# A change to a kernel

A Trainium2 kernel in raw Bass. Each change is traced through the code before it is run; then its result is given, and at the end why.

## The inputs

From the reference program:

~~~python
D_MODEL = 1024
BATCH = 1
SEQ = 256
DEPTH = 2
HEAD_DIM = 64
FOX_HEADS = 8
SB_HEADS = 8
DIFF_HEADS = 4
DIFF_VDIM = 2 * HEAD_DIM
FOX_WIDTH = FOX_HEADS * HEAD_DIM
SB_WIDTH = SB_HEADS * HEAD_DIM
DIFF_QK_WIDTH = DIFF_HEADS * 2 * HEAD_DIM
DIFF_V_WIDTH = DIFF_HEADS * DIFF_VDIM
BRANCH_WIDTH = 512
N_BRANCHES = 3
Q_BLOCK = 128
FFN_DIM = 3584
N_EXPERTS = 8
TOP_K = 2
RMS_EPS = 1e-6
ALIBI_MAX_BIAS = 8.0
N_DENSE = (DEPTH + 1) // 2
N_MOE = DEPTH // 2
SPLIT_SIZES = (FOX_WIDTH, FOX_WIDTH, FOX_WIDTH, FOX_HEADS,
               SB_WIDTH, SB_WIDTH, SB_WIDTH,
               DIFF_QK_WIDTH, DIFF_QK_WIDTH, DIFF_V_WIDTH,
               N_BRANCHES * D_MODEL)
IN_DIM = sum(SPLIT_SIZES)
kernel_name = 'hybrid_fox_stickbreak_diffattn_moe_block'
_drawn_inputs = setup_inputs
def setup_inputs(seed: int = 0) -> dict:
    key = jax.random.key(seed)
    ks = jax.random.split(key, 20)
    f32 = jnp.float32
    def nrm(k, shape, s):
        return jax.random.normal(k, shape, f32) * s
    return {
        'x': nrm(ks[0], (BATCH, SEQ, D_MODEL), 1.0),
        'c': nrm(ks[1], (BATCH, D_MODEL), 1.0),
        'w_ada': nrm(ks[2], (DEPTH, 2, D_MODEL, 3 * D_MODEL), D_MODEL ** -0.5),
        'b_ada': nrm(ks[3], (DEPTH, 2, 3 * D_MODEL), 0.01),
        'norm_g': 1.0 + nrm(ks[4], (DEPTH, 4, D_MODEL), 0.02),
        'w_in': nrm(ks[5], (DEPTH, D_MODEL, IN_DIM), D_MODEL ** -0.5),
        'fox_f_bias': 2.0 + nrm(ks[6], (DEPTH, FOX_HEADS), 0.5),
        'diff_lambda': nrm(ks[7], (DEPTH, 4, HEAD_DIM), 0.1),
        'diff_subln_g': 1.0 + nrm(ks[8], (DEPTH, DIFF_VDIM), 0.02),
        'w_branch': nrm(ks[9], (DEPTH, N_BRANCHES, BRANCH_WIDTH, D_MODEL), BRANCH_WIDTH ** -0.5),
        'w_out': nrm(ks[10], (DEPTH, D_MODEL, D_MODEL), D_MODEL ** -0.5),
        'ffn_w_gate': nrm(ks[11], (N_DENSE, D_MODEL, FFN_DIM), D_MODEL ** -0.5),
        'ffn_w_up': nrm(ks[12], (N_DENSE, D_MODEL, FFN_DIM), D_MODEL ** -0.5),
        'ffn_w_down': nrm(ks[13], (N_DENSE, FFN_DIM, D_MODEL), FFN_DIM ** -0.5),
        'moe_router': nrm(ks[14], (N_MOE, D_MODEL, N_EXPERTS), D_MODEL ** -0.5),
        'moe_w_gate': nrm(ks[15], (N_MOE, N_EXPERTS, D_MODEL, FFN_DIM), D_MODEL ** -0.5),
        'moe_w_up': nrm(ks[16], (N_MOE, N_EXPERTS, D_MODEL, FFN_DIM), D_MODEL ** -0.5),
        'moe_w_down': nrm(ks[17], (N_MOE, N_EXPERTS, FFN_DIM, D_MODEL), FFN_DIM ** -0.5),
    }
def setup_inputs(seed=0):
    import zlib
    import numpy as np
    out = dict(_drawn_inputs(seed))
    spreads = {}
    factors = {}
    for name, (base, spread) in spreads.items():
        noise = np.random.default_rng([zlib.crc32(name.encode()), seed]).standard_normal(out[name].shape)
        drawn = base * np.exp(spread * noise) if base else spread * noise
        out[name] = __import__('jax').numpy.asarray(drawn.astype(out[name].dtype))
    for name, factor in factors.items():
        out[name] = (out[name] * factor).astype(out[name].dtype)
    return out
~~~

## The kernel

This version passes the check below. Parts that the changes do not touch are left out, as marked.

~~~python
import math
from contextlib import ExitStack
import concourse.bass as bass
from concourse import mybir
F32 = mybir.dt.float32
F32R = mybir.dt.float32r
I32 = mybir.dt.int32
ACT = mybir.ActivationFunctionType
ALU = mybir.AluOpType
AX = mybir.AxisListType
P = 128
D = 1024
SEQ = 256
TILES = SEQ // P
KC = D // P
HEAD = 64
NE = 8
FFN = 3584
NB = 512
UC = 2
# ... lines 21 to 24 left out
MASKED = -float(2 ** 100)
# ... lines 26 to 32 left out
FED_TO_PE = ("spare_skip", "spare_hi", "spare_lo", "xs", "diag", "ada_bias", "ada_start", "g_pre", "h", "hT_hi", "hT_lo", "w_hi", "w_lo", "ada_sum", "ident", "ident_r", "ones", "values_in", "qkT",
             "staged", "oT_hi", "oT_lo", "o_rows", "probs", "probsT", "dist_r", "slope_r", "mask_r", "cum_mov",
             "cum_sel", "aT_hi", "aT_lo", "act_s", "xg_hi", "xg_lo", "xrow", "pick_rows", "w_hi_more", "w_lo_more",
# ... lines 36 to 40 left out
WIDE = 1024
UNIT = UC * WIDE
# ... lines 43 to 112 left out
def build(nc, x, c, w_ada, b_ada, norm_g, w_in, fox_f_bias, diff_lambda, diff_subln_g, w_branch,
# ... lines 114 to 116 left out
    with ctx:
# ... lines 118 to 125 left out
        xs = sb("xs", [P, TILES, D])
# ... lines 127 to 131 left out
        eT_hi = sb("eT_hi", [P, WIDE // P, P], F32R)
        eT_lo = sb("eT_lo", [P, WIDE // P, P], F32R)
        eT_hi_end = sb("eT_hi_end", [P, NB // P, P], F32R)
        eT_lo_end = sb("eT_lo_end", [P, NB // P, P], F32R)
        e_gate = sb("e_gate", [P, WIDE])
# ... lines 137 to 154 left out
        ones = sb("ones", [P, P])
        tri = sb("tri", [P, P])
        tri_strict = sb("tri_strict", [P, P])
# ... lines 158 to 219 left out
        xg_hi = sb("xg_hi", [P, KC, P], F32R, into=moe_stack)
        xg_lo = sb("xg_lo", [P, KC, P], F32R, into=moe_stack)
        xrow = sb("xrow", [P, D], into=moe_stack)
        e_act = sb("e_act", [P, WIDE], into=moe_stack)
        pick_rows = sb("pick_rows", [P, TILES, P], into=moe_stack)
        slots = sb("slots", [P, P], into=moe_stack)
        rt = sb("rt", [P, 20, TILES, NE], into=moe_stack)
# ... lines 227 to 244 left out
        ps = ctx.enter_context(nc.psum_tensor("ps", [P, 8, NB], F32))
# ... lines 246 to 249 left out
        hi_ready, lo_ready, unit_used = sem("hi_ready"), sem("lo_ready"), sem("unit_used")
# ... lines 251 to 284 left out
        row_ready, xT_filled = sem("row_ready"), sem("xT_filled")
# ... lines 286 to 290 left out
        full_by_act, full_by_dve = sem("full_by_act"), sem("full_by_dve")
        count_done, passes_ready, moeconst_ready = sem("count_done"), sem("passes_ready"), sem("moeconst_ready")
        rows_picked, xg_half, xg_ready, summed = sem("rows_picked"), sem("xg_half"), sem("xg_ready"), sem("summed")
# ... lines 294 to 337 left out
        def moe_place(i, pas):
            return pas * MOE_UNITS + (FFN_AT[1] + i)
        def moe_raw(i):
            s = i % MOE_RAW
            return (raw_wide[:, s] if s < MOE_RAW // 2 else raw_more[:, s - MOE_RAW // 2])[:, 0:MOE_SIZE[i]]
        def moe_landings(i, pas):
            return pas * (16 * MOE_UNITS // MOE_RAW) + 16 * (i // MOE_RAW + 1)
        def moe_w(i):
            s = i % SPLIT
            pair = (hi_wide[:, s], lo_wide[:, s]) if s < SPLIT // 2 else (
                w_hi_more[:, s - SPLIT // 2], w_lo_more[:, s - SPLIT // 2])
            return [w[:, 0:MOE_SIZE[i]] for w in pair]
# ... lines 350 to 369 left out
        def y_block(s, i, t):
            c = i if s % 2 else 1 - i
            return ps[:, 2 * c + t], slice(c * NB, (c + 1) * NB)
# ... lines 373 to 380 left out
            return 4 + 8 * (s - 1) + 4 * t
        def act_fills(s, t, b):
            return 2 + 5 * (s - 1) + 3 * t + {0: 1, 2: 2, 3: 3}[b]
        def dve_fills(s, t, b):
            return 2 + 3 * (s - 1) + t + {1: 1, 3: 2}[b]
        def raw_left(t, half):
            return pairs_left(3, 0) + 2 * t + half
        def raw_x(t, half):
            return ps[:, 4 + 2 * t + half].rearrange("p (c k) -> p c k", k=P)
        def rows_left(s, t):
            return 2 + 4 * s + 2 * t
        def gate_bank(s):
            return [6, 4, 6, 2][s]
        def y_units(s, i):
            return [MIX_UNITS, MIX_AT[1], FFN_AT[1]][s] - (2 if i == 0 else 0)
        xg_full = full.rearrange("p b c (t k) -> p (b c t) k", t=TILES)
        def gathered_x(bank, k):
            return ps[:, bank + k // 4, (k % 4) * P:(k % 4 + 1) * P]
        def by_chunk(tile):
            return tile.rearrange("p (a c) k -> p a (c k)", a=HALF)
        def by_tile(hT, c0=0, nc_=KC):
            return hT[:, c0:c0 + nc_, :].rearrange("p c (t k) -> p t c k", t=TILES)
        def ada_rows(s):
            return w_ada[s // 2, s % 2].rearrange("(p k) n -> k p n", k=KC)
        def rows_of_g(layer, k):
            return norm_g[layer, k:k + 1, :].partition_broadcast(P)
        def job_reads(layer, j):
            return 15 * layer + (j + 1 if j < 9 else 9 + (j - 7) // 2)
        def merges(layer, j):
            return 6 * layer + (j - 8) // 2
        block = ctx.enter_context(nc.Block())
        @block.sync
        def _(sp):
            def load_unit(u, src):
                s, slot = raw_slot(u)
                if not (isinstance(u[1], int) and place(u) < RAW):
                    sp.wait_ge(lo_ready, place(u) - RAW + 1)
# ... lines 418 to 467 left out
            def ffn(u0, w_gate, w_up, w_down):
                def wide(at, step, w, cols):
                    for k in range(4):
                        load_unit((u0 + at + k, step), chunks(w)[:, UC * k:UC * (k + 1), cols])
# ... lines 472 to 477 left out
                wide(0, 0, w_gate, slice(0, NB))
                wide(4, 0, w_up, slice(0, NB))
# ... lines 480 to 482 left out
                wide(8, 0, w_gate, slice(NB, 2 * NB))
# ... lines 484 to 493 left out
                wide(12, FB - 2, w_up, slice((FB - 1) * NB, FB * NB))
# ... lines 495 to 503 left out
            def moe_source(i, e):
                (kind, f), k = MOE_ORDER[i // 4], i % 4
                width = MOE_SIZE[i] // UC
                if kind == "d":
                    rows = MOE_SIZE[i] // WIDE * P
                    at = f * WIDE + k * rows
                    return chunks(expert(moe_w_down, e)[at:at + rows])
                w = expert(moe_w_gate if kind == "g" else moe_w_up, e)
                return chunks(w)[:, UC * k:UC * (k + 1), f * WIDE:f * WIDE + width]
            def moe(pas, e, begun=0):
                first = isinstance(pas, int) and pas == 0
                for i in range(begun, MOE_UNITS):
                    if first and i < MOE_RAW:
                        sp.wait_ge(lo_ready, FFN_AT[1])
                    else:
                        sp.wait_ge(lo_ready, moe_place(i, pas) - MOE_RAW + 1)
                    src = moe_source(i, e)
                    sp.dma_start(moe_raw(i).rearrange("p (c n) -> p c n", n=src.shape[2]), src
# ... lines 522 to 526 left out
                    if i == 25:
                        if not first:
                            sp.wait_ge(xT_filled, pas + 2)
                        sp.wait_ge(rows_spread, 64)
                        sp.dma_start(xrow[:], block_of(slot_rows, pas + 1)).then_inc(xrow_landed, 16)
                    if i == 20:
                        if not first:
                            sp.wait_ge(out_stored, pas * 16)
                        sp.sem_inc(out_free, 1)
            sp.dma_start(c_col[:], c.rearrange("b (p k) -> p (b k)", p=P)).then_inc(c_landed, 16)
            for k in range(KC):
# ... lines 538 to 544 left out
                elif k == 1:
                    sp.dma_start(xs[:], x.rearrange("b (t p) d -> p (b t) d", p=P)).then_inc(x_landed, 16)
# ... lines 547 to 551 left out
            sp.wait_ge(lo_ready, FFN_AT[1])
            for i in range(MOE_RAW // 2):
                src = moe_source(i, 0)
                sp.dma_start(moe_raw(i).rearrange("p (c n) -> p c n", n=src.shape[2]), src
# ... lines 556 to 568 left out
            for t in range(TILES):
                sp.wait_ge(x_ready, 7 + t)
                sp.dma_start(out[0, t * P:(t + 1) * P, :], xs[:, t]).then_inc(stored, 16)
            sp.wait_ge(stored, 16 * TILES)
        @block.gpsimd
        def _(pool):
            own = Own(pool, pool_own)
            own(nc.gpsimd.memset(ada_bias[:], 0.0))
            own(nc.gpsimd.memset(ones[:], 1.0))
# ... lines 578 to 582 left out
            own(nc.gpsimd.affine_select(out=tri[:], in_=ones[:], compare_op=ALU.is_ge, fill=0.0,
                                        base=0, pattern=[[1, P]], channel_multiplier=-1))
            nc.gpsimd.affine_select(out=tri_strict[:], in_=ones[:], compare_op=ALU.is_gt, fill=0.0,
                                    base=0, pattern=[[1, P]], channel_multiplier=-1).then_inc(consts_ready, 1)
            for layer in range(2):
# ... lines 588 to 599 left out
                for k in range(8):
                    own(nc.gpsimd.tensor_scalar(cum_sel[:, k], ones[:], own_rows[:, k:k + 1], None, ALU.mult))
                for m, op in enumerate((ALU.is_ge, ALU.is_gt)):
# ... lines 603 to 639 left out
        def _(pe):
            mm = nc.tensor.matmul
            def unit(u, banks, stationary, c0, opens, closes):
                whi, wlo = w_slot(u)
                pe.wait_ge(lo_ready, place(u) + 1)
                for t, bank in enumerate(banks):
                    for k in range(UC):
                        hi, lo = stationary(t, c0 + k)
                        mm(bank, hi, whi[:, k], start=opens and k == 0, stop=False)
                        mm(bank, hi, wlo[:, k], start=False, stop=False)
                        last = mm(bank, lo, whi[:, k], start=False, stop=closes and k == UC - 1)
                return last.then_inc(unit_used, 1)
            def tile_unit(u, t, bank, stationary, c0, opens, closes, sums=None, ks=range(UC)):
                whi, wlo = w_slot(u)
                if t == 0:
                    pe.wait_ge(lo_ready, place(u) + 1)
                for k in ks:
                    hi, lo = stationary(t, c0 + k)
                    mm(bank, hi, whi[:, k], start=opens and k == 0, stop=False)
                    if sums is not None:
                        column_sum(2, sums, ada_rows_summed, 1 - sums, (4 * k,))
                    mm(bank, hi, wlo[:, k], start=False, stop=False)
                    if sums is not None:
                        column_sum(2, sums, ada_rows_summed, 1 - sums, (4 * k + 1,))
                    last = mm(bank, lo, whi[:, k], start=False, stop=closes and k == UC - 1)
# ... lines 665 to 697 left out
            def narrow(o, t, w, chunks_=range(KC)):
                for k in chunks_:
                    for part, x in enumerate(of(hT_hi, hT_lo)(t, k)):
                        last = mm(o, x, w[:, k].rearrange("p a n -> p (a n)"), start=k == 0 and part == 0,
                                  stop=k == KC - 1 and part == 1)
                return last
            def bcast_sum(r, bank):
                for c in range(HALF):
                    last = mm(ps[:, bank + c], ones[:], ada_sum[:, r, c * NB:(c + 1) * NB], start=True, stop=True)
# ... lines 707 to 713 left out
            def column_sum(s, i, tile, part, blocks=range(KC)):
                for k in blocks:
                    last = mm(ps[:, sums_bank(s, i), i * KC + k:i * KC + k + 1],
                              tile[:, part * D + k * P:part * D + (k + 1) * P], ones[:, 0:1], start=True, stop=True)
# ... lines 718 to 724 left out
            def turn_g():
                pe.wait_ge(gpre_landed, 16)
                for k in range(KC):
                    last = mm(ps[:, 0, (KC + k) * 4:(KC + k + 1) * 4], g_pre[:, k * P:(k + 1) * P], ident[:, 0:4],
                              start=True, stop=True)
                last.then_inc(g_turned, 1)
            def on_zeros(bank, n):
                for _ in range(n):
                    mm(ps[:, bank], zero_r[:, 0:P], zero_r[:], start=True, stop=True)
            def turn_rows():
                for t in range(TILES):
                    pe.wait_ge(diag_ready, t + 1)
                    for k in range(KC):
                        last = mm(turned_x(k)[:, t * P:(t + 1) * P], xs[:, t, k * P:(k + 1) * P], diag[:, t],
# ... lines 739 to 741 left out
            def turn_tile(s, t):
# ... lines 743 to 745 left out
                for k in range(KC):
                    last = mm(turned_pair(s, t, k // UC)[:, k % UC], xs[:, t, k * P:(k + 1) * P], diag[:, t],
# ... lines 748 to 752 left out
            def mixer(layer):
# ... lines 754 to 757 left out
                def event(e):
# ... lines 759 to 765 left out
                    elif what == "cum":
                        take_t(key)
                        pe.wait_ge(logf_ready, layer + 1)
                        mm(psT[:, 0:8], tri[:], fgate[:, 3, 0], start=True, stop=True)
                        mm(psT[:, 8:16], ones[:], fgate[:, 3, 0], start=True, stop=False)
                        mm(psT[:, 8:16], tri[:], fgate[:, 3, 1], start=False, stop=True).then_inc(t_filled, 1)
# ... lines 772 to 833 left out
                def products(n, chunk, banks):
                    for b in (1, 0):
                        keys = (b + 1) * P
                        for half in range(2):
                            rows = slice(half * HEAD, (half + 1) * HEAD)
                            last = mm(banks[half][:, b * P:b * P + keys], qkT[rows, n, 0, chunk, b * P:(b + 1) * P],
                                      qkT[rows, n, 1, chunk, 0:keys], start=False, stop=True, skip_group_check=True)
                    return last
                def pair_scores(k):
# ... lines 843 to 854 left out
                    for half in range(2):
                        diag = banks[half].rearrange("p (a n) -> p a n", n=P)[:, 0::2]
                        if branch == FOX:
                            mm(banks[half], cum_sel[:, hd + half], cum_mov[:], start=True, stop=False,
                               skip_group_check=True)
                        mm(diag, ident_r[:], mask_r[:, branch].unsqueeze(1).to_broadcast([P, TILES, P]),
                           start=branch == SB, stop=False, skip_group_check=True)
                    products(branch, hd // 2, banks).then_inc(scores_done, 2)
                def diff_scores(k):
# ... lines 864 to 870 left out
                    for m in range(2):
                        mm(banks[m], slope_r[:, hd], dist_r[:], start=True, stop=False, skip_group_check=True)
                    products(DIFF % 2, hd, banks).then_inc(scores_done, 1)
                def values(k):
# ... lines 875 to 886 left out
                    for b in range(TILES):
                        o = psO[:, at + b * width:at + (b + 1) * width]
                        for s in range(b + 1):
                            last = mm(o, probsT[:, k % 2, (b + s) * P:(b + s + 1) * P],
# ... lines 891 to 933 left out
            def ffn(u0):
# ... lines 935 to 956 left out
                for c in range(HALF):
                    for bank in downs[c]:
                        mm(bank, zero_r[:, 0:P], zero_r[:], start=True, stop=False)
# ... lines 960 to 972 left out
            def turn_xrow(pas):
# ... lines 974 to 977 left out
                last.then_inc(xT_filled, 1)
            def moe(pas, last_one=False):
                def group(kind, f, units=range(4)):
                    banks = {"g": [4] if f == FT - 1 else [4, 5], "u": [5] if f == FT - 1 else [6, 7], "d": [0, 1]}[kind]
                    for k in units:
                        i = MOE_AT[kind, f] + k
                        pe.wait_ge(lo_ready, moe_place(i, pas) + 1)
                        whi, wlo = moe_w(i)
                        cols = len(banks) * NB
                        n = MOE_SIZE[i] // cols
                        for b, bank in enumerate(banks):
                            for c in range(n):
                                if kind != "d":
                                    hi, lo = xg_hi[:, n * k + c], xg_lo[:, n * k + c]
# ... lines 992 to 995 left out
                                at = slice(c * cols + b * NB, c * cols + (b + 1) * NB)
                                opens = k == 0 and c == 0 and (kind != "d" or f == 0)
                                closes = k == 3 and c == n - 1 and (kind != "d" or f == FT - 1)
                                mm(ps[:, bank], hi, whi[:, at], start=opens, stop=False)
                                mm(ps[:, bank], hi, wlo[:, at], start=False, stop=False)
                                last = mm(ps[:, bank], lo, whi[:, at], start=False, stop=closes)
# ... lines 1002 to 1011 left out
                if isinstance(pas, int):
                    pe.wait_ge(xg_ready, 1)
                    group("g", 0, (0, 1))
                    pe.wait_ge(xg_ready, 2)
                    group("g", 0, (2, 3))
                else:
                    pe.wait_ge(xg_ready, pas + 2)
# ... lines 1019 to 1050 left out
            def turn_own():
                pe.wait_ge(gate_ready, 4)
                pe.wait_ge(own_picked, 1)
                for t in range(TILES):
                    mm(ps[:, 2, t * P:(t + 1) * P], pick_rows[:, t], ident[:], start=True, stop=False)
                    last = mm(ps[:, 2, t * P:(t + 1) * P], diag[:, t], ident[:], start=False, stop=True)
                last.then_inc(own_turned, 1)
            def add_last():
                for t in range(TILES):
                    pe.wait_ge(sum_lo, t + 1)
                    for b in range(HALF):
                        for n, part in enumerate((hi_wide, lo_wide)):
                            mm(ps[:, 4 + 2 * t + b], ident_r[:], part[:, t, WIDE + b * NB:WIDE + (b + 1) * NB],
                               start=n == 0, stop=False)
                    for b in range(HALF):
                        pe.wait_ge(last_lo, b + 1)
                        cols = slice(WIDE + b * NB, WIDE + (b + 1) * NB)
                        mm(ps[:, 4 + 2 * t + b], own_sel[:, t], w_hi_more[:, 0, cols], start=False, stop=False)
                        mm(ps[:, 4 + 2 * t + b], own_sel[:, t], w_lo_more[:, 0, cols], start=False, stop=True
                           ).then_inc(block_done, 1)
            def gather_first():
                pe.wait_ge(rows_picked, 1)
                for k in range(KC):
                    for t in range(TILES):
                        last = mm(ps[:, 6 + k // 4, (k % 4) * P:(k % 4 + 1) * P], xs[:, t, k * P:(k + 1) * P],
                                  pick_rows[:, t], start=t == 0, stop=t == TILES - 1)
                    if k % 4 == 3:
                        last.then_inc(xT_filled, 1)
            pe.wait_ge(consts_ready, 1)
            pe.wait_ge(rows_blank, 1)
            on_zeros(1, 14)
            for k in range(KC):
                pe.wait_ge(start_landed[k], 16)
                on_zeros(1, 4)
                if k == 2:
                    turn_g()
                if k == 5:
                    turn_rows()
            for i in range(2):
                modulation(0, i)
            mixer(0)
            ffn(FFN_AT[0])
            mixer(1)
            def turn_raw(t):
                pe.wait_ge(gate_ready, 3)
                pe.wait_ge(x_ready, 5 + t)
                for k in range(KC):
                    last = nc.tensor.transpose(raw_x(t, k // 4)[:, k % 4], xs[:, t, k * P:(k + 1) * P], ident[:])
                    if k % 4 == 3:
                        last.then_inc(hT_filled, 1)
            def logits(t, half):
                pe.wait_ge(hT_ready, raw_left(t, half) + 1)
                return narrow(ps[:, t, 0:2 * NE], t, wr_split, range(4 * half, 4 * half + 4))
            turn_raw(0)
            pe.wait_ge(wr_ready, 1)
# ... lines 1106 to 1125 stand in the diff
            pe.wait_ge(passes_ready, 1)
            final = pe.value_load(expert_i[0:1, MAX_OVER + 1:MAX_OVER + 2], min_val=NE - 1,
                                  max_val=NE - 1 + MAX_OVER)
            with pe.Fori(1, final) as pas:
                moe(pas)
            moe(final, True)
            add_last()
        @block.scalar
        def _(act):
            own = Own(act, act_own)
            go = nc.scalar.activation
            def split(u):
                const, step = u
                act.wait_ge(raw_landed[raw_slot(u)[0]], landings(u))
                if not isinstance(step, int) or slot_free(u):
                    act.wait_ge(unit_used, slot_free(u))
                go(w_slot(u)[0], raw_slot(u)[1], ACT.Copy).then_inc(hi_ready, 1)
# ... lines 1143 to 1166 left out
            def square_rows(s, t):
# ... lines 1168 to 1171 left out
                own(go(mod_junk[:], xs[:, t], ACT.Square, accum_out=stat[:, 10 + t:11 + t]))
# ... lines 1173 to 1175 left out
            def fill_pair(s, t, b):
                if b % 2 == 0 or (t == 0 and b == 3):
# ... lines 1178 to 1180 left out
                    for k in range(UC):
                        last = modulated(xg_full[:, UC * b + k], turned_pair(s, t, b)[:, k], UC * b + k)
                    last.then_inc(full_by_act, 1)
                    act.wait_ge(full_by_act, act_fills(s, t, b))
                else:
                    act.wait_ge(full_by_dve, dve_fills(s, t, b))
                go(by_tile(hT_hi, UC * b, UC)[:, t], xg_full[:, UC * b:UC * b + UC], ACT.Copy).then_inc(hT_half, 1)
# ... lines 1188 to 1217 left out
            def last_result(final):
                act.wait_ge(first_closed, final + 1)
                go(w_hi_more[:, 0, WIDE:WIDE + NB], ps[:, 0], ACT.Copy, scale=own_weight[:, 0:1]).then_inc(last_hi, 1)
                act.wait_ge(unit_used, final * MOE_UNITS + (MOE_UNITS + FFN_AT[1]))
                go(w_hi_more[:, 0, WIDE + NB:2 * WIDE], ps[:, 1], ACT.Copy, scale=own_weight[:, 0:1]
                   ).then_inc(last_hi, 1)
            def last_close():
                for t in range(TILES):
                    for b in range(HALF):
# ... lines 1227 to 1229 left out
                        act.sem_inc(block_squared, 1)
# ... lines 1231 to 1236 left out
            def modulated(out, rows, k):
                return go(out, rows, ACT.Identity, bias=mod_col[:, 1, k:k + 1], scale=mod_col[:, 0, k:k + 1])
            def first_norm():
# ... lines 1240 to 1243 left out
                for b in range(KC // UC):
                    if b % 2 == 0:
# ... lines 1246 to 1248 left out
                        for k in range(UC):
                            last = modulated(full[:, b % 2, k], turned_x(UC * b + k), UC * b + k)
                        last.then_inc(full_by_act, 1)
                        act.wait_ge(full_by_act, b // 2 + 1)
                    else:
                        act.wait_ge(full_by_dve, b // 2 + 1)
# ... lines 1255 to 1257 left out
            def first_block(i):
                act.wait_ge(moe_landed[i], moe_landings(i, 0))
                go(moe_w(i)[0], moe_raw(i), ACT.Copy).then_inc(hi_ready, 1)
            def mixer(layer):
# ... lines 1262 to 1265 left out
                def event(e):
# ... lines 1267 to 1310 left out
                    elif what == "exp":
# ... lines 1312 to 1321 left out
                        for m in range(2 if branch == DIFF else 1):
                            bank, buf = (4 + m, m) if branch == DIFF else (4 + k % 2, k % 2)
                            for b in range(TILES):
                                at = slice(b * P, b * P + (b + 1) * P)
# ... lines 1326 to 1388 left out
            def moe(pas, last_one=False):
                first = isinstance(pas, int)
                def splits(lo, hi):
                    for i in range(lo, hi):
                        act.wait_ge(moe_landed[i % MOE_RAW], moe_landings(i, pas))
                        if not (first and i < SPLIT):
                            act.wait_ge(unit_used, moe_place(i, pas) - SPLIT + 1)
                        go(moe_w(i)[0], moe_raw(i), ACT.Copy).then_inc(hi_ready, 1)
                def silu(f):
                    act.wait_ge(unit_used, moe_place(MOE_AT["g", f] + 4, pas))
# ... lines 1399 to 1401 left out
                def turned(f):
# ... lines 1403 to 1405 left out
                    else:
                        go(by_chunk(eT_hi), ps[:, 6:8], ACT.Copy).then_inc(aT_half, 1)
                def gathered(half):
                    for k in range(4 * half, 4 * half + 4):
                        last = modulated(xg_full[:, k], gathered_x(2, k), k)
# ... lines 1411 to 1414 left out
                def sum_split(t):
                    act.wait_ge(summed, t + 1)
                    go(hi_wide[:, t, WIDE:2 * WIDE], y_rows[:, 0, t], ACT.Copy).then_inc(sum_hi, 1)
# ... lines 1418 to 1430 left out
                if last_one:
                    act.wait_ge(out_free, pas + 1)
                    act.sem_inc(rows_final, 1)
# ... lines 1434 to 1451 left out
                act.wait_ge(xT_filled, pas + 3)
                act.wait_ge(xg_ready, pas + 2)
# ... lines 1454 to 1459 left out
                go(xg_hi[:], xg_full, ACT.Copy).then_inc(xg_half, 1)
# ... lines 1461 to 1463 left out
                act.wait_ge(out_free, n)
                go(half_rows(e_out), ps[:, 0:2], ACT.Copy).then_inc(out_copied, 1)
            act.wait_ge(c_landed, 16)
            go(c_silu[:], c_col[:], ACT.Silu).then_inc(c_ready, 1)
            act.wait_ge(consts_ready, 1)
            go(ident_r[:], ident[:], ACT.Copy)
            use_exp_ln()
            first_norm()
            mixer(0)
            use_exp_ln()
            seam(0, FFN_AT[0])
            ffn(FFN_AT[0])
            done[0] = FFN_AT[0] + PASS_UNITS
            use_exp_ln()
            seam(1, MIX_AT[1])
# ... lines 1479 to 1502 stand in the diff
                                  max_val=NE - 1 + MAX_OVER)
            with act.Fori(1, final) as pas:
                moe(pas)
            moe(final, True)
            use_exp_ln()
            last_result(final)
            last_close()
        @block.vector
        def _(dve):
            own = Own(dve, dve_own)
            tt, ts, stt = nc.vector.tensor_tensor, nc.vector.tensor_scalar, nc.vector.scalar_tensor_tensor
            copy = nc.vector.tensor_copy
            reduce = nc.vector.tensor_reduce
            def split(u):
                dve.wait_ge(hi_ready, place(u) + 1)
                whi, wlo = w_slot(u)
                tt(wlo, raw_slot(u)[1], whi.bitcast(F32), ALU.subtract).then_inc(lo_ready, 1)
# ... lines 1520 to 1524 left out
            def piece(p, s, part, c0, bias=None):
# ... lines 1526 to 1535 left out
                if bias is not None:
                    dve.wait_ge(ada_used, p[0] + 1)
                    dve.sem_inc(bias_used, 1)
# ... lines 1539 to 1550 left out
            def scale_block(s, t, i):
                dve.wait_ge(y_squared, 4 * s + 2 * t + i + 1)
                y, cols = y_block(s, i, t)
                tt(h[:, t, cols], y, mod_gate[:, cols], ALU.mult).then_inc(y_scaled, 1)
            def add_rows(s, t):
                dve.wait_ge(y_scaled, 4 * s + 2 * t + 2)
                dve.wait_ge(rstd_ready, rows_left(s, t) + 1)
                stt(xs[:, t], h[:, t], stat[:, 8 + t:9 + t], xs[:, t], ALU.mult, ALU.add).then_inc(x_ready, 1)
            def diagonal(s, t):
                dve.wait_ge(rstd_ready, rows_left(s - 1, t) + 2 if s else t + 1)
                ts(diag[:, t], ident[:], stat[:, 14 + t:15 + t], None, ALU.mult).then_inc(diag_ready, 1)
            def fill_pair(s, t, b):
# ... lines 1563 to 1565 left out
                cols = lambda row: mod_col[:, row, UC * b:UC * b + UC].unsqueeze(2).to_broadcast([P, UC, P])
                whole = xg_full[:, UC * b:UC * b + UC]
                own(tt(whole, turned_pair(s, t, b), cols(0), ALU.mult))
                own(tt(whole, whole, cols(1), ALU.add))
                dve.sem_inc(full_by_dve, 1)
            def low_pair(s, t, b):
                dve.wait_ge(hT_half, pairs_left(s, t) + b + 1)
                tt(by_tile(hT_lo, UC * b, UC)[:, t], xg_full[:, UC * b:UC * b + UC],
                   by_tile(hT_hi, UC * b, UC)[:, t].bitcast(F32), ALU.subtract).then_inc(hT_ready, 1)
            def router_weights():
# ... lines 1576 to 1582 left out
                tt(wr_split[:, :, 1], wr_scaled[:], wr_split[:, :, 0].bitcast(F32), ALU.subtract
                   ).then_inc(wr_ready, 1)
            def raw_low(t, half):
                dve.wait_ge(hT_half, raw_left(t, half) + 1)
                tt(by_tile(hT_lo, 4 * half, 4)[:, t], raw_x(t, half), by_tile(hT_hi, 4 * half, 4)[:, t].bitcast(F32),
                   ALU.subtract).then_inc(hT_ready, 1)
# ... lines 1589 to 1626 left out
            def last_close():
                dve.wait_ge(gate_ready, 4)
                def scaled(t, b):
                    cols = slice(b * NB, (b + 1) * NB)
                    own(tt(h[:, t, cols], ps[:, 4 + 2 * t + b], mod_gate[:, cols], ALU.mult))
                for t in range(TILES):
# ... lines 1633 to 1636 left out
                    stt(xs[:, t], h[:, t], stat[:, 8 + t:9 + t], xs[:, t], ALU.mult, ALU.add).then_inc(x_ready, 1)
            def first_norm():
                dve.wait_ge(scale_ready, 2)
                for b in range(KC // UC):
                    if b % 2 == 0:
# ... lines 1642 to 1644 left out
                        for k in range(UC):
                            own(modulated(full[:, 1, k], turned_x(UC * b + UC + k), UC * b + UC + k))
                        dve.sem_inc(full_by_dve, 1)
                    dve.wait_ge(hT_half, b + 1)
                    tt(hT_lo[:, UC * b:UC * b + UC], full[:, b % 2], hT_hi[:, UC * b:UC * b + UC].bitcast(F32),
                       ALU.subtract).then_inc(hT_ready, 1)
                    if b < 2:
                        split_to(2 + b)
            def modulated(out, rows, k):
                return ts(out, rows, mod_col[:, 0, k:k + 1], mod_col[:, 1, k:k + 1], ALU.mult, ALU.add)
            def mixer(layer):
                heads0, uses0 = NH * layer, NT * layer
                base = MIX_AT[layer]
                def event(e):
                    what = e[1]
                    if what == "wff":
                        dve.wait_ge(wff_half, layer + 1)
                        tt(wff_split[:, :, 1], wff[:], wff_split[:, :, 0].bitcast(F32), ALU.subtract
                           ).then_inc(wff_ready, 1)
                    elif what == "ff":
# ... lines 1665 to 1669 left out
                        dve.sem_inc(t_read, 1)
                    elif what == "lam":
# ... lines 1672 to 1676 left out
                        stt(fgate[:, 3], fgate[:, 0], 0.0, fgate[:, 2], ALU.min, ALU.subtract).then_inc(logf_ready, 1)
                    elif what == "cum":
# ... lines 1679 to 1681 left out
                        own(tt(cum_split[:, :, 8:16], src, cum_split[:, :, 0:8].bitcast(F32), ALU.subtract))
                        copy(cum[:, :, 0:16], cum_split[:].bitcast(F32))
                        own(ts(cum[:, :, 16:32], cum_split[:].bitcast(F32), -1.0, None, ALU.mult))
                        dve.sem_inc(cumrows_ready, 1)
                        dve.sem_inc(t_read, 1)
                    elif what == "lam2":
                        dve.wait_ge(lam_b, layer + 1)
                        own(tt(lam[:, 4:5], lam[:, 3:4], lam[:, 2:3], ALU.subtract))
                        own(ts(lam[:, 5:6], lam[:, 4:5], -lam_init[layer], None, ALU.add))
                        own(ts(subln[:], subln[:], 1.0 - lam_init[layer], None, ALU.mult))
                    elif what == "scores":
                        k = e[2]
                        branch = HEADS[k][0]
                        if branch == SB:
# ... lines 1696 to 1698 left out
                            for b in range(TILES):
                                at = slice(b * P, b * P + (b + 1) * P)
# ... lines 1701 to 1703 left out
                            tt(soft[:, k % 2], z, tail[:], ALU.subtract).then_inc(loga_ready, 1)
                            return
                        dve.wait_ge(scores_done, heads0 + k + 1)
                        for b in range(TILES):
                            at = slice(b * P, b * P + (b + 1) * P)
# ... lines 1709 to 1713 left out
                    elif what == "combine":
# ... lines 1715 to 1718 left out
                        own(ts(s[:, 10:12], s[:, 10:12], lam[:, 5:6], None, ALU.mult))
                        for b in range(TILES):
                            at = slice(b * P, b * P + (b + 1) * P)
                            last = ts(probs[:, 1, at], probs[:, 1, at], s[:, 10 + b:11 + b], None, ALU.mult)
                        own(last)
                        for b in range(TILES):
                            at = slice(b * P, b * P + (b + 1) * P)
# ... lines 1726 to 1754 left out
                    elif what == "oT":
                        _, _, n, t = e
                        dve.wait_ge(t_half, 6 * layer + 2 * n + t + 1)
                        tt(by_tile(oT_lo, 0, 4)[:, t], psT.rearrange("p (c k) -> p c k", k=P),
                           by_tile(oT_hi, 0, 4)[:, t].bitcast(F32), ALU.subtract).then_inc(t_read, 1)
# ... lines 1760 to 1777 left out
                    elif what == "mergedT":
                        half = e[2]
                        dve.wait_ge(mT_half, 2 * layer + half + 1)
                        for t in range(TILES):
                            last = tt(by_tile(hT_lo, 4 * half, 4)[:, t],
                                      ps[:, 4 + 2 * half + t].rearrange("p (c k) -> p c k", k=P),
                                      by_tile(hT_hi, 4 * half, 4)[:, t].bitcast(F32), ALU.subtract)
# ... lines 1785 to 1797 left out
            def ffn(u0):
# ... lines 1799 to 1806 left out
                def turned(f):
                    dve.wait_ge(aT_half, f + 1)
                    for t in range(TILES):
                        last = tt(by_tile(aT_lo, 0, 4)[:, t], ups[:, t].rearrange("p (c k) -> p c k", k=P),
                                  by_tile(aT_hi, 0, 4)[:, t].bitcast(F32), ALU.subtract)
# ... lines 1812 to 1834 left out
            def moe_split(i, pas):
                whi, wlo = moe_w(i)
                dve.wait_ge(hi_ready, moe_place(i, pas) + 1)
                tt(wlo, moe_raw(i), whi.bitcast(F32), ALU.subtract).then_inc(lo_ready, 1)
            def moe(pas, last_one=False):
                def splits(lo, hi):
                    for i in range(lo, hi):
                        moe_split(i, pas)
# ... lines 1843 to 1846 left out
                def sum_rest(t):
                    dve.wait_ge(sum_hi, t + 1)
                    tt(lo_wide[:, t, WIDE:2 * WIDE], y_rows[:, 0, t], hi_wide[:, t, WIDE:2 * WIDE].bitcast(F32),
                       ALU.subtract).then_inc(sum_lo, 1)
                def product(f):
                    dve.wait_ge(silu_done, moe_steps(f, pas) + 1)
                    dve.wait_ge(unit_used, moe_place(MOE_AT["u", f] + 4, pas))
# ... lines 1854 to 1856 left out
                def turned(f):
                    dve.wait_ge(aT_half, moe_steps(f, pas) + 1)
                    if f == FT - 1:
                        ins = tt(eT_lo_end.rearrange("p c k -> p (c k)"), ps[:, 5],
                                 eT_hi_end.rearrange("p c k -> p (c k)").bitcast(F32), ALU.subtract)
                    else:
                        ins = tt(by_chunk(eT_lo), ps[:, 6:8], by_chunk(eT_hi).bitcast(F32), ALU.subtract)
# ... lines 1864 to 1903 left out
                dve.wait_ge(xg_half, pas + 3)
                tt(xg_lo[:], xg_full, xg_hi[:].bitcast(F32), ALU.subtract).then_inc(xg_ready, 1)
                splits(47, 48)
            def pick_first():
                for t in range(TILES):
                    last = ts(pick_rows[:, t], slots[:], route[:, 0, t, 0:1], rs[:, 9, t:t + 1],
                              ALU.is_equal, ALU.mult)
                last.then_inc(rows_picked, 1)
            def pick_own():
                own(ts(expert_f[:, 8:9], expert_f[:, MAX_OVER:MAX_OVER + 1], float(P), -float(P), ALU.mult, ALU.add))
                own(ts(row_own[:], row_f[:], expert_f[:, 8:9], None, ALU.subtract))
                for q, tile in enumerate((pick_rows, diag)):
                    for t in range(TILES):
                        last = ts(tile[:, t], slots[:], row_own[:, q, t:t + 1], rs[:, 7 + q, t:t + 1],
                                  ALU.is_equal, ALU.mult)
                last.then_inc(own_picked, 1)
            def keep_own():
                dve.wait_ge(own_turned, 1)
                reduce(own_weight[:], ps[:, 2, 0:TILES * P], AX.X, ALU.add)
                ts(own_sel[:], ps[:, 2, 0:TILES * P].rearrange("p (t k) -> p t k", t=TILES), 0.0, None, ALU.is_gt
                   ).then_inc(own_kept, 1)
            def routing():
                bc = lambda col: col.unsqueeze(2).to_broadcast([P, TILES, NE])
                both = ps[:, 0:TILES, 0:2 * NE].rearrange("p t (a e) -> p a t e", a=2)
                own(copy(rt[:, 0], both[:, 0]))
                own(tt(rt[:, 0], rt[:, 0], both[:, 1], ALU.add))
                for t in range(TILES):
                    own(stt(rt[:, 0, t], rt[:, 0, t], stat[:, 14 + t:15 + t], ps[:, 0, 2 * NE:3 * NE],
                            ALU.mult, ALU.add))
                for a in range(2):
                    logits, equal, first, hot = rt[:, 5 * a], rt[:, 5 * a + 1], rt[:, 5 * a + 2], rt[:, 5 * a + 3]
                    own(reduce(rs[:, 2 * a], logits, AX.X, ALU.max))
                    own(tt(equal, logits, bc(rs[:, 2 * a]), ALU.is_equal))
                    own(tt(first, equal, rank[:], ALU.mult))
                    own(reduce(rs[:, 2 * a + 1], first, AX.X, ALU.max))
                    own(tt(hot, first, bc(rs[:, 2 * a + 1]), ALU.is_equal))
                    if a == 0:
                        own(stt(rt[:, 5], hot, FAR, logits, ALU.mult, ALU.add))
                tt(rs[:, 4], rs[:, 2], rs[:, 0], ALU.subtract).then_inc(wdiff_ready, 1)
# ... lines 1943 to 1956 stand in the diff
                                                 ALU.add, ALU.add))
                own(ts(expert_f[:, MAX_OVER:MAX_OVER + 1], rt[:, 11, 0, NE - 1:NE], float(NE), None, ALU.add))
                for j in range(MAX_OVER):
                    own(stt(rt[:, 12 + j, 0], rt[:, 11, 0], float(j + 1), rt[:, 10, 0], ALU.is_equal, ALU.mult))
                    own(tt(rt[:, 12 + j, 1], rt[:, 12 + j, 0], index[:], ALU.mult))
                    own(reduce(expert_f[:, j:j + 1], rt[:, 12 + j, 1], AX.X, ALU.add))
                own(ts(expert_f[:, MAX_OVER + 1:MAX_OVER + 2], expert_f[:, MAX_OVER:MAX_OVER + 1], -1.0, None, ALU.add))
                own(copy(expert_i[:, 0:MAX_OVER + 2], expert_f[:, 0:MAX_OVER + 2]))
                dve.sem_inc(passes_ready, 1)
            def rows_of_slots():
                rows, base, over, jump = rt[:, 4], rt[:, 9, 0], rt[:, 15], rt[:, 16, 0]
                bc = lambda row: row.unsqueeze(1).to_broadcast([P, TILES, NE])
                own(ts(base, index[:], float(P), None, ALU.mult))
                own(tt(rows, route[:, 0], bc(base), ALU.add))
                own(ts(over, route[:, 0], float(P), None, ALU.is_ge))
                own(stt(jump, rt[:, 11, 0], float(P), base, ALU.mult, ALU.subtract))
                own(ts(jump, jump, float(P * (NE - 2)), None, ALU.add))
                own(tt(over, over, bc(jump), ALU.mult))
                own(tt(rows, rows, over, ALU.add))
                for q in range(2):
                    own(tt(rt[:, 17 + q], rt[:, 3 + 5 * q], rows, ALU.mult))
                    own(reduce(row_f[:, q], rt[:, 17 + q], AX.X, ALU.add))
                copy(row_i[:], row_f[:]).then_inc(row_ready, 1)
            def last_result():
                for b in range(HALF):
                    cols = slice(WIDE + b * NB, WIDE + (b + 1) * NB)
                    dve.wait_ge(last_hi, b + 1)
                    stt(w_lo_more[:, 0, cols], ps[:, b], own_weight[:, 0:1], w_hi_more[:, 0, cols].bitcast(F32),
                        ALU.mult, ALU.subtract).then_inc(last_lo, 1)
# ... lines 1986 to 1988 left out
            dve.sem_inc(rows_blank, 1)
            dve.wait_ge(c_ready, 1)
            dve.wait_ge(consts_ready, 1)
            for k in range(KC):
# ... lines 1993 to 2000 left out
                if k == 0:
                    dve.wait_ge(start_used, 2)
                    dve.sem_inc(bias_used, 2)
                if k == 3:
                    for t in range(TILES):
                        diagonal(0, t)
                    dve.wait_ge(g_turned, 1)
                    own(copy(g_col[:], ps[:, 0, 4 * KC:8 * KC].rearrange("p (k a) -> p k a", a=4)))
            split_to(1)
            for i in range(2):
                scale(0, i)
            first_norm()
            mixer(0)
            seam(0, FFN_AT[0])
            ffn(FFN_AT[0])
            done[0] = FFN_AT[0] + PASS_UNITS
            seam(1, MIX_AT[1])
            mixer(1)
            router_seam()
            dve.wait_ge(rstd_ready, rows_left(2, 1) + 2)
# ... lines 2021 to 2037 stand in the diff
            final = dve.value_load(expert_i[0:1, MAX_OVER + 1:MAX_OVER + 2], min_val=NE - 1,
                                  max_val=NE - 1 + MAX_OVER)
            with dve.Fori(1, final) as pas:
                moe(pas)
            moe(final, True)
            last_result()
            last_close()
_INS = ["x", "c", "w_ada", "b_ada", "norm_g", "w_in", "fox_f_bias", "diff_lambda", "diff_subln_g", "w_branch",
        "w_out", "ffn_w_gate", "ffn_w_up", "ffn_w_down", "moe_router", "moe_w_gate", "moe_w_up", "moe_w_down"]
_OUTS = [((1, SEQ, D), "float32")]
def kernel(**inputs):
    import numpy as _np
    import concourse.bacc as _bacc
    from concourse import mybir as _mybir
    from concourse.bass_utils import run_bass_kernel_spmd as _run
# ... lines 2053 to 2064 left out
~~~

## The check

Each version is built for the chip and then run in the instruction-level simulator with its race detector on. The run must end, and the outputs must be finite and agree with the reference within bounds. A version can fail by a data race, a semaphore race, a deadlock, NaN or inf, wrong values, a read of memory that it has not written, or a refusal by the build. The simulator fills memory that was never written with NaN and refuses most reads of bytes that still belong to an earlier tile.

## Change 1, to the kernel above

~~~diff
--- before.py
+++ after.py
@@ -1106,20 +1106,19 @@
             mm(ps[:, 0, 2 * NE:3 * NE], ones[:], wr_shift[:], start=True, stop=True)
             on_zeros(2, 8)
             turn_raw(1)
-            on_zeros(2, 2)
             for t in range(TILES):
                 for half in range(2):
                     last = logits(t, half)
             last.then_inc(router_done, 1)
             bcast_sum(region(3, 2), gate_bank(3))
-            on_zeros(4, 4)
+            on_zeros(4, 2)
             pe.wait_ge(sel_ready, 1)
             chosen = [route[:, 1, t] for t in range(TILES)]
             mm(ps[:, 1, 0:NE], tri_strict[:], chosen[0], start=True, stop=True)
             mm(ps[:, 1, NE:2 * NE], ones[:], chosen[0], start=True, stop=False)
-            mm(ps[:, 1, NE:2 * NE], tri_strict[:], chosen[1], start=False, stop=True)
-            mm(ps[:, 1, 2 * NE:3 * NE], ones[:], chosen[0], start=True, stop=False)
-            mm(ps[:, 1, 2 * NE:3 * NE], ones[:], chosen[1], start=False, stop=True).then_inc(count_done, 1)
+            mm(ps[:, 1, NE:2 * NE], tri_strict[:], chosen[1], start=False, stop=True).then_inc(count_done, 1)
+            mm(ps[:, 0, 3 * NE:4 * NE], ones[:], chosen[0], start=True, stop=False)
+            mm(ps[:, 0, 3 * NE:4 * NE], ones[:], chosen[1], start=False, stop=True).then_inc(count_done, 1)
             on_zeros(4, 3)
             gather_first()
             moe(0)
@@ -1479,24 +1478,23 @@
             mixer(1)
             use_exp_ln()
             router_seam()
+            first_block(0)
             for t in range(TILES):
                 go(h[:, t], xs[:, t], ACT.Copy, scale=stat[:, 14 + t:15 + t]).then_inc(xhat_ready, 1)
-            first_block(0)
             act.wait_ge(wdiff_ready, 1)
             go(rs[:, 5], rs[:, 4], ACT.Exp).then_inc(wexp_ready, 1)
             use_silu()
-            for i in range(1, 3):
-                first_block(i)
+            first_block(1)
             for half in range(2):
+                act.wait_ge(xT_filled, half + 1)
+                for k in (range(2) if half == 0 else range(4, KC)):
+                    last = modulated(xg_full[:, k], gathered_x(6, k), k)
+                last.then_inc(full_by_act, 1)
+                act.wait_ge(full_by_act, act_fills(3, 0, 0) + half)
                 if half == 0:
-                    act.wait_ge(xT_filled, 1)
-                    for k in range(4):
-                        last = modulated(xg_full[:, k], gathered_x(6, k), k)
-                    last.then_inc(full_by_act, 1)
-                    act.wait_ge(full_by_act, act_fills(3, 0, 0))
-                else:
                     act.wait_ge(full_by_dve, dve_fills(3, 0, 1))
                 go(by_chunk(xg_hi)[:, half], by_chunk(xg_full)[:, half], ACT.Copy).then_inc(xg_half, 1)
+            first_block(2)
             moe(0)
             act.wait_ge(passes_ready, 1)
             final = act.value_load(expert_i[0:1, MAX_OVER + 1:MAX_OVER + 2], min_val=NE - 1,
@@ -1943,14 +1941,28 @@
                 own(tt(route[:, 1], rt[:, 3], rt[:, 8], ALU.add))
                 dve.sem_inc(sel_ready, 1)
                 own(tt(rs[:, 9], route[:, 1, :, 0], stat[:, 14:16], ALU.mult))
+                first_split(0)
                 dve.wait_ge(count_done, 1)
                 own(copy(route[:, 0], ps[:, 1, 0:2 * NE].rearrange("p (t e) -> p t e", t=TILES)))
                 pick_first()
+                first_split(1).then_inc(lo_ready, 1)
+            def first_split(half):
+                whi, wlo = moe_w(0)
+                cols = slice(half * WIDE, (half + 1) * WIDE)
+                if half == 0:
+                    dve.wait_ge(hi_ready, moe_place(0, 0) + 1)
+                return tt(wlo[:, cols], moe_raw(0)[:, cols], whi[:, cols].bitcast(F32), ALU.subtract)
+            def gathered_low(half):
+                dve.wait_ge(xg_half, half + 1)
+                tt(by_chunk(xg_lo)[:, half], by_chunk(xg_full)[:, half], by_chunk(xg_hi)[:, half].bitcast(F32),
+                   ALU.subtract).then_inc(xg_ready, 1)
+            def weights_of_choice():
                 dve.wait_ge(wexp_ready, 1)
                 own(ts(rs[:, 6], rs[:, 5], 1.0, None, ALU.add))
                 own(nc.vector.reciprocal(rs[:, 7], rs[:, 6]))
                 own(tt(rs[:, 8], rs[:, 5], rs[:, 7], ALU.mult))
-                own(ts(rt[:, 10, 0], ps[:, 1, 2 * NE:3 * NE], float(P), None, ALU.is_gt))
+                dve.wait_ge(count_done, 2)
+                own(ts(rt[:, 10, 0], ps[:, 0, 3 * NE:4 * NE], float(P), None, ALU.is_gt))
                 dve.sem_inc(count_read, 1)
             def second_passes():
                 own(nc.vector.tensor_tensor_scan(rt[:, 11, 0], rt[:, 10, 0], zero_r[:, 0:NE].bitcast(F32), 0.0,
@@ -2021,17 +2033,15 @@
             dve.wait_ge(moeconst_ready, 1)
             dve.wait_ge(router_done, 1)
             routing()
-            moe_split(0, 0)
-            for half in range(2):
-                if half == 0:
-                    dve.wait_ge(xT_filled, 2)
-                    for k in range(4, KC):
-                        own(modulated(xg_full[:, k], gathered_x(6, k), k))
-                    dve.sem_inc(full_by_dve, 1)
-                dve.wait_ge(xg_half, half + 1)
-                tt(by_chunk(xg_lo)[:, half], by_chunk(xg_full)[:, half], by_chunk(xg_hi)[:, half].bitcast(F32),
-                   ALU.subtract).then_inc(xg_ready, 1)
-            for k in range(1, 6):
+            dve.wait_ge(xT_filled, 1)
+            for k in range(2, 4):
+                last = modulated(xg_full[:, k], gathered_x(6, k), k)
+            last.then_inc(full_by_dve, 1)
+            gathered_low(0)
+            weights_of_choice()
+            moe_split(1, 0)
+            gathered_low(1)
+            for k in range(2, 6):
                 moe_split(k, 0)
             gate(3)
             moe(0)
~~~

### Trace

1. The diff in order.
- PE: `on_zeros(2, 2)` is removed and `on_zeros(4, 4)` becomes `on_zeros(4, 2)`. The total-count pair moves from bank 1 columns 16:24 to bank 0 columns 24:32, and `count_done` is now incremented twice.
- ACT: `first_block(0)` moves ahead of the `h` copies and `first_block(2)` moves behind the gather loop. The loop now fills xg_full chunks 0,1 (half 0) and 4..7 (half 1), with two increments of `full_by_act`.
- DVE, routing: `moe_split(0, 0)` becomes two half subtractions around the `count_done` wait. The choice weights move to `weights_of_choice`, which waits `count_done` 2 and reads bank 0.
- DVE, main: fills chunks 2,3 after `xT_filled` 1, then `gathered_low(0)`, `weights_of_choice`, `moe_split(1, 0)`, `gathered_low(1)` and splits 2..5.

2. Do the removed zero matmuls carry an ordering? `on_zeros` only runs `mm(ps[:, bank], zero_r...)` with no wait and no increment. Banks 2 and 4 simply receive fewer dummy writes. `bcast_sum(region(3, 2), gate_bank(3))` with `gate_bank(3)` = 2 opens banks 2 and 3 with `start=True` anyway. Closed.

3. Is bank 0 safe for the moved counts? Bank 0 holds logits in columns 0:16 and the shift in 16:24, read by DVE in `routing()` through `own(...)`. PE waits `sel_ready` 1, incremented by DVE after those reads. `start=True` clears the bank's bits, but no group in bank 0 is still open: all logits closed at `router_done`. While PE writes bank 0, DVE may read bank 1 columns 0:16 after `count_done` 1; those are different banks. PE completes matmuls in order, so value 1 means the bank 1 groups are done and value 2 means bank 0 columns 24:32 are done.

4. Can moe's down projection overwrite bank 0 before DVE reads it? Group "d" writes banks [0, 1]. Whether it waits `count_read`, which still follows the moved read, is in left-out lines. There is also a printed bound: the old read sat in bank 1 and was exposed to the same group. Nothing printed shows a fault.

5. Split of block 0. `first_split(0)` waits `hi_ready` at `moe_place(0, 0) + 1`, subtracts columns 0:1024, and `first_split(1)` covers 1024:2048 and increments `lo_ready` once. The same DVE queue finishes the first half before the second, so one increment still covers unit 0. A full g block is UNIT = 2·1024 elements, so both slices match it. ACT issues `first_block(0)` before waiting `wdiff_ready`, so DVE's wait inside routing can be met. The `h` copies it passed contain no wait, so no ordering is lost.

6. Does any cycle appear? ACT passes `wdiff_ready`, gives `wexp_ready`, issues block 1 and waits `xT_filled` 1. PE gives that after `rows_picked`, which DVE gives in `pick_first` after `count_done` 1. DVE then waits `xT_filled` 1, fills, and increments `full_by_dve` to dve_fills(3,0,1) = 2+6+0+1 = 9. ACT waits 9 and gives `xg_half` 1. DVE gives `xg_ready` 1, needs `wexp_ready` (given) and `count_done` 2 (PE passed it before the gather), and splits block 1 (hi issued before the loop). ACT's half 1 needs `xT_filled` 2 and its own count 14, and DVE's `gathered_low(1)` follows. Block 2's hi copy follows the loop. No cycle is found.

7. Counts of `full_by_act`: act_fills(3,0,0) = 2+10+0+1 = 13, plus half gives 13 and 14. Two increments meet them. A later wait on this semaphore would lie in left-out lines (the rest of `gathered`), and cannot be judged.

8. Which bytes does xg_full receive? Half 0: ACT 0,1 and DVE 2,3. Half 1: ACT 4..7. All eight chunks are covered. DVE's increment rides its second instruction on an in-order queue, and ACT waits for 9 before copying half 0. DVE reads xg_full in `gathered_low` only after `xg_half`. SBUF contents are ordered.

9. Which PSUM banks are read? `gathered_x(6, k)` is `ps[:, 6 + k // 4, (k % 4) * P:...]`. Before the change ACT read k = 0..3, all in bank 6, and DVE read k = 4..7, all in bank 7. Now ACT reads k = 0,1 in bank 6 columns 0:256, and DVE reads k = 2,3 in bank 6 columns 256:512. Both cover all 128 partitions, hence every quadrant.

10. Does a semaphore order those two reads? ACT enters at `act.wait_ge(xT_filled, 1)`; DVE enters at `dve.wait_ge(xT_filled, 1)`. Both are released by the same PE increment. ACT increments `full_by_act` after its reads, but DVE does not wait on it. DVE increments `full_by_dve` after its reads, and ACT waits on it only after its own two activations. Neither direction is closed. DVE's earlier work (`first_split(1)`) may delay it, but a delay is not an order.

11. Are two reads of disjoint columns a conflict? The Trainium skill's PSUM page says that two engines on one bank and quadrant collide, with ScalarE-read against VectorE-read included and disjoint columns no protection; readers then mostly get wrong data. The surrounding code fits: `scale_block` waits `y_squared` although its product uses only y and the gate, and `last_result` takes bank b on DVE only after `last_hi` b+1. For half 1, ACT alone reads bank 7, which is clean.

12. PE's later writes to banks 6 and 7 (group "u") come after `xg_ready` 2, hence after every gather read. This place closes.

13. Ranking: the step 9 overlap in bank 6 is unordered on every schedule and is reached as soon as the first gather lands. Nothing else printed fails. The forecast is a PSUM bank conflict between ACT and DVE; the remaining doubt is whether the detector counts read against read.

Verdict before the run: it fails with a data race (chance of passing: 20 in 100).

### Result

The version failed with a data race.

~~~text
PsumBankConflict: PSUM bank conflict (core 0): Activation READ(ps) and the earlier DVE READ(ps) both use PSUM bank 6, partitions 0-31, and nothing orders them: the earlier instruction is DVE instruction #766 and engine Activation is only synchronized with DVE instructions through #763.
Prior Instruction I-11682 : DVE TensorScalarPtr out=[dt.float32@full_set+384:[[1024, 128], [1, 128]]] in=[dt.float32@ps_set+3456:[[4096, 128], [1, 128]], dt.float32@mod_col_set+3:[[16, 128], [1, 1]], dt.float32@mod_col_set+11:[[16, 128], [1, 1]]] op0=AluOpType.mult reverse0=False op1=AluOpType.add reverse1=False apply_transpose=False is_tensor_scalar_addr=False is_scalar_tensor_tensor=False is_tensor_tensor_scan=False negate_second_output=False  update:S[full_by_dve]++1
Current Instruction I-9300 : ACT Activation wait:S[xT_filled]>=1 out=[dt.float32@full_set:[[1024, 128], [1, 128]]] in=[dt.float32@ps_set+3072:[[4096, 128], [1, 128]], dt.float32@mod_col_set+8:[[16, 128], [1, 1]], dt.float32@mod_col_set:[[16, 128], [1, 1]], 0] func=ActivationFunctionType.Identity 
~~~

## Trying a fix

Steps 9 and 10 found it: I-9300 is ACT at k = 0 (3072), I-11682 is DVE at k = 3 (3456), both bank 6. DVE needs `full_by_act` 13 first. Half 1's added count is moved to `own`, since left-out passes likely count that semaphore from 13.

~~~diff
--- before.py
+++ after.py
@@ -1490,8 +1490,10 @@
                 for k in (range(2) if half == 0 else range(4, KC)):
                     last = modulated(xg_full[:, k], gathered_x(6, k), k)
-                last.then_inc(full_by_act, 1)
-                act.wait_ge(full_by_act, act_fills(3, 0, 0) + half)
                 if half == 0:
+                    last.then_inc(full_by_act, 1)
+                    act.wait_ge(full_by_act, act_fills(3, 0, 0))
                     act.wait_ge(full_by_dve, dve_fills(3, 0, 1))
+                else:
+                    own(last)
                 go(by_chunk(xg_hi)[:, half], by_chunk(xg_full)[:, half], ACT.Copy).then_inc(xg_half, 1)
             first_block(2)
@@ -2035,4 +2037,5 @@
             routing()
             dve.wait_ge(xT_filled, 1)
+            dve.wait_ge(full_by_act, act_fills(3, 0, 0))
             for k in range(2, 4):
                 last = modulated(xg_full[:, k], gathered_x(6, k), k)
~~~

DVE now reads bank 6 only after both ACT reads. ACT gives 13 before it waits for `full_by_dve` 9, so no cycle arises. `full_by_act` again stands at 13 before `moe(0)`, as in the passing version. The remaining risks are the left-out body of `Own`, whose count grows by one on ACT, and left-out waits around `count_read`, which guard the moved bank 0 counts. Chance of passing: 84 in 100.

The patched version passed the check.

The run confirms that DVE's wait for `full_by_act` 13 closes the conflict in the simulator; the patched version was not run on a chip. It cures the fault and gives up the overlap of the two engines' half 0 fills. Gathering chunks 2 and 3 into a bank that no other engine uses at that time would be another cure. The `own(last)` hunk rests on a guess at left-out lines, and no run tested it alone.

## Why change 1 failed

The deciding rule is on the Trainium skill's PSUM page, and the check applies it: two engines on one bank and quadrant conflict, reads against reads and disjoint columns included. Before the change ACT read bank 6 and DVE read bank 7, so the gather reads needed no order between them.

On a chip, an overlap in time raises `PSUM_COLLISION` and mostly returns wrong data, by that page's measurements; this kernel was not run there.

The trace in hindsight. The forecast was right, by the real cause. Steps 9 and 10 decided it, and they hold. Recounted, 9, 13 and 14 hold too, as do the bank and column numbers.

The result settles the doubt left in step 13: the detector does count a read against a read. Step 4 rested on left-out lines for the wait on `count_read`, and step 7 for later waits on `full_by_act`. Step 12 also did: the printed lines show only the "g" groups around `xg_ready`, not where group "u" is issued. The patched version leaves the places of steps 4 and 12 as they were, which bears them out only in the simulator. It takes the second increment of `full_by_act` away, so its run does not answer the question of step 7.

To carry over. When work that reads one PSUM region is re-divided between ACT and DVE, work out the bank of each chunk for each engine, and require separate banks (or quadrants), or that the second engine waits for the first engine's last read of the shared bank before its own first read there, even if both only read disjoint columns.
